# A change to a kernel

A Trainium2 kernel in raw Bass. Each change is traced through the code before it is run; then its result is given, and at the end why.

## The inputs

From the reference program:

~~~python
D_MODEL = 1024
BATCH = 1
SEQ = 256
DEPTH = 1
CONV_DIM = 512
CONV_WIDTH = 3
NSA_HEADS = 8
NSA_KV_GROUPS = 2
NSA_HPG = NSA_HEADS // NSA_KV_GROUPS
NSA_HEAD_DIM = 64
NSA_DIM = NSA_HEADS * NSA_HEAD_DIM
CMP_LEN = 32
CMP_STRIDE = 16
CMP_HIDDEN = 256
SLC_LEN = 64
SLC_TOPN = 8
SLC_FORCE_BONUS = 1e6
WINDOW = 512
NSA_QBLOCK = 64
GDN_HEADS = 4
GDN_HEAD_DIM = 128
GDN_DIM = GDN_HEADS * GDN_HEAD_DIM
GDN_CONV = 4
GDN_CHUNK = 64
N_BRANCH = 3
BRANCH_DIM = 512
IN_SPLITS = (3 * CONV_DIM, NSA_DIM, 6 * NSA_KV_GROUPS * NSA_HEAD_DIM, 3 * NSA_HEADS, 3 * GDN_DIM, GDN_DIM, GDN_HEADS, GDN_HEADS)
D_IN = 3 * CONV_DIM + NSA_DIM + 6 * NSA_KV_GROUPS * NSA_HEAD_DIM + 3 * NSA_HEADS + 4 * GDN_DIM + 2 * GDN_HEADS
MOE_GROUPS = 4
EXPERTS_PER_GROUP = 8
N_EXPERTS = MOE_GROUPS * EXPERTS_PER_GROUP
TOPK_IN_GROUP = 2
EXPERT_FF = 512
MOE_BLOCK = 256
RMS_EPS = 1e-6
NEG_INF = -1e30
DEPTH_2 = 2
CHUNK = 64
Q_BLOCK = 128
N_MIXERS = 2
EPS = 1e-6
MLA_HEADS = 16
MLA_NOPE = 64
def setup_inputs(seed=0):
    out = dict(first_inputs(seed))
    for name, value in second_inputs(seed + 1).items():
        if name != "x":
            out[name + "_2"] = value
    return out
def setup_inputs(seed=0):
    import zlib
    import numpy as np
    out = dict(_drawn_inputs(seed))
    spreads = {}
    factors = {'nsa_qk_gain': 6.034,
     'cmp_pe': 8.0,
     'gdn_out_gain': 4.513,
     'b_gate': 8.0,
     'b_router_group': 5.425,
     'b_router_expert': 4.423,
     'mla_q_norm_2': 8.0,
     'mla_kv_norm_2': 4.15,
     'ssm_conv_b_2': 15.08,
     'ssm_d_2': 10.47,
     'ssm_norm_2': 3.048}
    for name, (base, spread) in spreads.items():
        noise = np.random.default_rng([zlib.crc32(name.encode()), seed]).standard_normal(out[name].shape)
        drawn = base * np.exp(spread * noise) if base else spread * noise
        out[name] = __import__('jax').numpy.asarray(drawn.astype(out[name].dtype))
    for name, factor in factors.items():
        out[name] = (out[name] * factor).astype(out[name].dtype)
    return out
~~~

## The kernel

This version passes the check below. Parts that the changes do not touch are left out, as marked.

~~~python
import math
from contextlib import ExitStack, nullcontext
import concourse.bass as bass
import numpy as np
from concourse import mybir
F32 = mybir.dt.float32
F32R = mybir.dt.float32r
U32 = mybir.dt.uint32
I32 = mybir.dt.int32
ALU = mybir.AluOpType
MUL, ADD, SUB, MIN, MAX, POW = ALU.mult, ALU.add, ALU.subtract, ALU.min, ALU.max, ALU.pow
ACT = mybir.ActivationFunctionType
AX = mybir.AxisListType
P = 128
T = 256
NT = T // P
D = 1024
KD = D // P
UNIT = 4096
# ... lines 20 to 23 left out
class Signal:
    def __init__(self, sem):
        self.sem, self.n, self.now, self.table, self.total = sem, 0, {}, None, 1
    def up(self, *name, by=1):
        self.n += by
        if name:
            self.now[name] = self.n
        return self.sem, by
    def of(self, *name):
        return self.sem, 1 if self.table is None else self.table[name]
# ... lines 34 to 69 left out
    def of(self, *use):
        return self.pairs[self.table[use] if self.table else 0]
    def empty(self, signal, *use):
        self.now.setdefault(use, []).append(signal.last())
class Ring:
# ... lines 75 to 77 left out
        self.units, self.emptied, self.now, self.next = [], None, {}, 0
# ... lines 79 to 87 left out
    def load_beside(self, e, u):
        src, tensor, loaded = self.beside[-u - 1]
        src = src(None)
        e.dma_start(tensor[:, :].rearrange("p (k n) -> p k n", k=src.shape[1]), src).then_inc(loaded, 16)
    def load(self, e, upto, expert=None):
        while self.next < upto:
            u = self.next
            src, columns = self.units[u][0](expert), self.units[u][1]
            if u >= SLOTS and self.emptied is not None:
                e.wait_ge(*self.emptied[u - SLOTS])
            dst = self.tensor[:, u % SLOTS, 0:columns]
            if len(src.shape) == 3:
                dst = dst.rearrange("p (k n) -> p k n", k=src.shape[1])
            e.dma_start(dst, src).then_inc(self.slot_loaded[u % SLOTS], 16)
            self.next += 1
# ... lines 103 to 115 left out
        self.ring, self.hi_t, self.lo_t = ring, hi, lo
# ... lines 117 to 155 left out
        unit, view, _, _ = self.parts[n]
# ... lines 157 to 172 left out
def settle(e, ins, signal, *name):
    ins.then_inc(*signal.up(*name))
    e.wait_ge(*signal.last())
def finished(e, *stages):
    for st in stages:
# ... lines 178 to 182 left out
        ins = p.matmul(o, l, r, start=n == 0, stop=n == len(terms) - 1)
# ... lines 184 to 202 left out
def eight(ps):
    return ps.rearrange("p (n c) -> p n c", n=8)
# ... lines 205 to 229 left out
        self.moe, self.st, self.banks, self.ring, self.split, self.in_rows = moe, st, banks, ring, split, in_rows
        self.units, self.three = {}, split is not None
# ... lines 232 to 235 left out
def block(nc, A, out):
    ctx = ExitStack()
    def semaphore(name):
        return ctx.enter_context(nc.semaphore(name))
    def sb(name, shape, dt=F32, where=None):
        return (where or ctx).enter_context(nc.sbuf_tensor(name, shape, dt))
    names = ("start", "ada", "mix", "gdn", "nsa", "merge", "proj", "moe1", "moe1_over", "mla", "ffn", "ssm", "ssm_out", "moe2",
             "moe2_over", "last")
    S = {name: Stage(name, semaphore) for name in names}
    consts = Signal(semaphore("consts_made"))
# ... lines 246 to 252 left out
    banks = Banks([psum[:, n, :] for n in range(4)])
    ring_t = sb("ring", [P, SLOTS, UNIT])
    ring = Ring(ring_t, semaphore, "ring")
    places = ExitStack()
    place_w = [sb(f"place_w{n}", [P, UNIT], where=places) for n in range(2)]
# ... lines 258 to 272 left out
    hT = sb("hT", [P, KD, T])
# ... lines 274 to 294 left out
    staged_rows, where = [], {}
    for g, group in enumerate(((("norm_mix", 8), ("norm_ffn", 8), ("norm_g_2", 32), ("conv_a_w", 12), ("gdn_conv_w", 48),
# ... lines 297 to 345 left out
    kb, Z = (hT[:, 4 * n:4 * n + 4, :].rearrange("p k t -> p (k t)").rearrange("p (n c) -> p n c", n=8) for n in range(2))
# ... lines 347 to 350 left out
    ns = ExitStack()
    q = sb("q", [P, NT, 512], where=ns)
    kv = sb("kv", [P, NT, 768], where=ns)
    dist = sb("dist", [P, NT, T], where=ns)
    distc = sb("distc", [P, NT, 15], where=ns)
# ... lines 356 to 363 stand in the diff
    nsa_s2 = sb("nsa_s2", [P, 4, T], where=ns)
    h1, h2 = (nsa_s2[:, n, 0:P] for n in range(2))
    h1T = sb("h1T", [P, 4, 32], where=ns)
# ... lines 367 to 373 stand in the diff
    nsa_s = [sb(f"nsa_s{b}", [P, 4, T], where=ns) for b in range(2)] + [nsa_s2]
    nsa_pT = [dup[:, :, :, :].rearrange("p a t c -> p (a t) c"),
              kcT[:, :, :].rearrange("p a t -> p (a t)").rearrange("p (n c) -> p n c", n=8)]
    sg1 = nsq
    nsa_mx = sb("nsa_mx", [P, 12, 4], where=ns)
    nsa_den = sb("nsa_den", [P, 12, 4], where=ns)
    ns.close()
# ... lines 381 to 383 left out
    place_ns = [sb(f"place_ns{n}", [P, UNIT], where=mg) for n in range(2)]
    mg.close()
    mix.close()
    def moe_tensors(M, rows_, where):
        t, n = M.name, M.n_exp
        M.rows = rows_
        M.best, M.index = sb("best" + t, [P, NT, 8], where=where), sb("index" + t, [P, NT, 8], U32, where=where)
        M.idx, M.wts = sb("idx" + t, [P, NT, 8], where=where), sb("wts" + t, [P, NT, 4], where=where)
        M.gate, M.one = sb("gate" + t, [P, NT, n], where=where), sb("one" + t, [P, NT, n], where=where)
        M.iota, M.slots = sb("iota" + t, [P, n], where=where), sb("slots" + t, [P, P], where=where)
        M.beyond = sb("beyond" + t, [P, M.blocks, P], where=where)
        M.pos, M.some = sb("pos" + t, [P, NT, n], where=where), sb("some" + t, [P, NT, n], where=where)
        M.sel, M.selg = sb("sel" + t, [P, NT, P], where=where), sb("selg" + t, [P, NT, P], where=where)
        M.selgT = sb("selgT" + t, [P, NT * P], F32R if M.three else F32, where=where)
        if M.three:
            beyond_first = ExitStack()
            M.xg, M.midT = sb("xg" + t, [P, KD, P], where=beyond_first), sb("midT" + t, [P, M.n_k, P], where=beyond_first)
# ... lines 401 to 404 left out
            M.sil = hT[:, 0:4, :].rearrange("p k t -> p (k t)").rearrange("p (a n) -> p a n", a=2)
# ... lines 406 to 408 left out
        else:
            M.xg = hT[:, 0:4, :].rearrange("p k t -> p (k t)").rearrange("p (k c) -> p k c", k=KD)
            M.sil, M.mid = sb("sil" + t, [P, 2, 512], where=where), sb("mid" + t, [P, 2, 512], where=where)
            M.midT, M.ysb = sb("midT" + t, [P, M.n_k, P], where=where), sb("ysb" + t, [P, D], where=where)
        M.over, M.rank, M.num, M.block = (sb(s + t, [1, n], where=where) for s in ("over", "rank", "num", "block"))
        M.tf = sb("tf" + t, [1, 1 + 2 * M.most_over], where=where)
        M.tab = tables[t]
    fe = ExitStack()
    xn_ffn, ss_ffn = sb("xn_ffn", [P, NT, D], where=fe), sb("ss_ffn", [P, NT], where=fe)
# ... lines 418 to 422 left out
    moe1 = Moe("1", 32, 512, False, ROOM, MOST_OVER_GROUPED)
    moe_tensors(moe1, [xn_ffn[:, :, :]], fe)
    moe1.gain8, moe1.acc = gain_pk[:, :], x
    pos_f, kq = sb("pos_f", [NT, P], where=fe), sb("kq", [P, 2, NT, 16], where=fe)
    place_fe = [sb(f"place_fe{n}", [P, UNIT], where=fe) for n in range(2)]
# ... lines 428 to 451 left out
    mqT = hT[0:96, :, :].rearrange("p (b h) t -> p b h t", b=2)
# ... lines 453 to 489 left out
    Mt += [hT[:, k:k + 2, :].rearrange("p k t -> p (k t)")[:, 0:3 * P] for k in (4, 6)]
    y_ssm = hT[:, 0:4, :].rearrange("p k t -> p (k t)").rearrange("p (t n) -> p t n", t=NT)
# ... lines 492 to 504 left out
    moe2.gain8, moe2.acc = None, total
# ... lines 506 to 509 left out
    unit = {}
    def columns_unit(name, w, c0, n, views=None):
        unit[name] = ring.add(lambda e: rows(w[:, c0:c0 + n]), w.shape[0] // P * n)
# ... lines 513 to 517 left out
    for n, c0 in enumerate((0, 512, 1024)):
        columns_unit(("conv", n), w_in, c0, 512, feature_parts())
    for n, c0 in enumerate((O_GQ, O_GQ + 512, O_GQ + 1024, O_GZ)):
# ... lines 521 to 546 left out
    for half in range(2):
        columns_unit(("out", half), w_out, 512 * half, 512, row_parts(512))
    def expert_units(run, i, gate, up, down):
        M = run.moe
        for ch, n in enumerate(M.chunks):
            for g, w in enumerate((gate, up)):
                u = run.units[i, g, ch] = run.ring.add(lambda e, w=w, ch=ch, n=n: run.in_rows(w(e)[:, 512 * ch:512 * ch + n]), KD * n)
# ... lines 554 to 556 left out
        for k0 in range(0, M.n_k, 4):
            kn = min(4, M.n_k - k0)
            u = run.units[i, 2, k0] = run.ring.add(lambda e, k0=k0, kn=kn: rows(down(e)[128 * k0:128 * (k0 + kn), :]), kn * D)
            if run.split:
# ... lines 561 to 567 stand in the diff
            run1.units[i, g, n] = ring.add_beside(lambda _: w[n], places[i, g, n], semaphore(f"place{g}{n}_loaded"))
        else:
            run1.units[i, g, n] = ring.add(lambda _: w[n], UNIT)
    for i in range(32 // GROUP):
        for g, name in enumerate(("w_expert_gate", "w_expert_up")):
# ... lines 573 to 578 left out
    units_moe1 = len(ring.units)
# ... lines 580 to 590 left out
    for half in range(2):
        mla_out_unit(half)
    ff_chunks = [min(512, 2816 - c0) // P for c0 in range(0, 2816, 512)]
    for c, nf in enumerate(ff_chunks):
        columns_unit(("ff", 0, c), A["ffn_w_gate_2"][0], 512 * c, nf * P, feature_parts(nf))
        columns_unit(("ff", 1, c), A["ffn_w_up_2"][0], 512 * c, nf * P, feature_parts(nf))
    for c, nf in enumerate(ff_chunks):
# ... lines 598 to 618 left out
    def norm_rows_act(a, st, xn, ss, by_rows=False):
# ... lines 620 to 636 left out
    def norm_dve(v, st, xn, ss, gain, shift, h, by_rows=False, beside=None):
# ... lines 638 to 641 left out
        for k4 in (0, 4):
            v.wait_ge(*st.pe.of("hT", k4))
            ps = banks.of(st.name, "hT", k4)
            for k in range(2):
                src = ps[:, k * T:(k + 1) * T]
                if shift is None:
                    ins = v.tensor_scalar(hT[:, k4 + k, :], src, gain(k4 + k), None, MUL)
                else:
                    ins = v.tensor_scalar(hT[:, k4 + k, :], src, gain(k4 + k), shift(k4 + k), MUL, ADD)
                ins.then_inc(*st.dve.up("hT", k4))
            banks.empty(st.dve, st.name, "hT", k4)
            if h is not None:
                for k in ((0, 2) if k4 == 0 else (2, 0)):
                    two = slice(k4 + k, k4 + k + 2)
                    v.wait_ge(*st.act.of("h_hi", k4 + k))
                    v.tensor_tensor(h[1][:, two, :], hT[:, two, :], h[0][:, two, :].bitcast(F32), SUB).then_inc(*st.dve.up("h", k4))
    def norm_pe(p, st, xn, idle):
        for k4 in (0, 4):
            ps = banks.take(p, st.name, "hT", k4)
            if k4 == 0:
                constant_products(p, ps, ident, idle)
                p.wait_ge(*st.dve.of("xn"))
                p.wait_ge(*st.act.of("xn"))
            for k in range(4):
                for t in range(NT):
                    ins = p.transpose(ps[:, k * T + t * P:k * T + t * P + P], xn[:, t, (k4 + k) * P:(k4 + k + 1) * P],
                                      ident[:, :])
            ins.then_inc(*st.pe.up("hT", k4))
    def norm_turned_act(a, st, h, gain, shift):
        for k4 in (0, 4):
            a.wait_ge(*st.pe.of("hT", k4))
            ps = banks.of(st.name, "hT", k4)
            for k in (2, 3):
                a.activation(hT[:, k4 + k, :], ps[:, k * T:(k + 1) * T], ACT.Identity if shift else ACT.Copy, scale=gain(k4 + k),
                             bias=shift(k4 + k) if shift else 0.0).then_inc(*st.act.up("hT", k4))
            banks.empty(st.act, st.name, "hT", k4)
            if h is not None:
                for k in ((0, 2) if k4 == 0 else (2, 0)):
                    a.wait_ge(*(st.act if k else st.dve).of("hT", k4))
                    a.copy(h[0][:, k4 + k:k4 + k + 2, :], hT[:, k4 + k:k4 + k + 2, :]).then_inc(*st.act.up("h_hi", k4 + k))
    def by_feature_pe(p, u, h, n_tiles=4, ready=None, begin=None, idle=0):
        ps = banks.take(p, "unit", u)
# ... lines 684 to 715 left out
        for half, out_ in enumerate(outs):
# ... lines 717 to 745 left out
        v.tensor_scalar(w, y, 1.0, None, ADD).then_inc(*st.dve.up(name, "one"))
# ... lines 747 to 771 left out
    def start_sync(s):
        def load(dst, src):
            s.dma_start(dst, src).then_inc(*small.up(by=16))
# ... lines 775 to 806 left out
        st = S["start"]
        p.wait_ge(*consts.of("ident"))
        p.wait_ge(*staged_loaded.end())
        ps = banks.take(p, "start", "cols")
# ... lines 811 to 814 left out
        st = S["start"]
# ... lines 816 to 818 left out
        ps = banks.of("start", "cols")
# ... lines 820 to 824 left out
        st = S["mix"]
# ... lines 826 to 831 left out
        st = S["mix"]
# ... lines 833 to 870 left out
        st = S["mix"]
# ... lines 872 to 883 left out
        ps = banks.of("unit", u).rearrange("p (f t) -> p f t", f=4)
# ... lines 885 to 900 left out
        st = S["ada"]
        p.wait_ge(*S["start"].act.of("cond"))
        ps = banks.take(p, "ada", layer, n)
# ... lines 904 to 916 left out
        st = S["ada"]
# ... lines 918 to 923 left out
        st = S["ada"]
        p.wait_ge(*st.act.of("ada", layer, n))
        ps = banks.take(p, "ada_turned", layer, n)
# ... lines 927 to 930 left out
        st = S["ada"]
# ... lines 932 to 937 left out
        half, n = step // 6, step % 6
# ... lines 939 to 941 left out
        half, n, u, part = merge_part(r, step)
# ... lines 943 to 947 left out
        ps = banks.held_by("unit", u)
# ... lines 949 to 975 left out
        half, n, u, part = merge_part(r, step)
# ... lines 977 to 980 left out
        st = S["merge"]
# ... lines 982 to 984 left out
        if (r, half) in ((0, 1), (2, 0), (2, 1), (1, 0)):
# ... lines 986 to 990 left out
        half, n, u, part = merge_part(r, step)
# ... lines 992 to 995 left out
        st = S["merge"]
# ... lines 997 to 1039 left out
        st = S["mix"]
# ... lines 1041 to 1050 left out
        for base, sign in ((0, 1), (None, -1)):
# ... lines 1052 to 1061 left out
        st = S["gdn"]
        e = st.pe
        ps = banks.take(p, "thin")
# ... lines 1065 to 1072 left out
        for half in range(2):
# ... lines 1074 to 1084 left out
        ps = banks.take(p, "rows")
# ... lines 1086 to 1091 left out
        ps = banks.take(p, "kk")
# ... lines 1093 to 1095 left out
        ps = banks.take(p, "kq")
# ... lines 1097 to 1102 left out
        ps = banks.take(p, "LT")
        transposes(p, ps, [L[:, n, :] for n in range(8)]).then_inc(*e.up("LT"))
        ps = banks.take(p, "k")
        transposes(p, ps, [kT(n % 4, n // 4) for n in range(8)]).then_inc(*e.up("k"))
        ps = banks.take(p, "v")
        transposes(p, ps, [qkvT[:, 8 + n % 4, (n // 4) * P:(n // 4 + 1) * P] for n in range(8)]).then_inc(*e.up("v"))
        p.wait_ge(*st.dve.of("XT", 0))
        ps = banks.take(p, "X")
# ... lines 1111 to 1135 left out
        ps = banks.take(p, "U")
# ... lines 1137 to 1139 left out
        ps = banks.take(p, "WT")
# ... lines 1141 to 1144 left out
        ps = banks.take(p, "ST")
# ... lines 1146 to 1149 left out
        ps = banks.take(p, "WS")
# ... lines 1151 to 1156 left out
        ps = banks.take(p, "AU")
# ... lines 1158 to 1161 left out
        ps = banks.take(p, "oT")
# ... lines 1163 to 1165 left out
    def gdn_act(a):
        st = S["gdn"]
# ... lines 1168 to 1179 left out
        for half in range(2):
# ... lines 1181 to 1184 left out
        for half in range(2):
# ... lines 1186 to 1196 left out
        a.copy(LT[:, :, :], eight(banks.of("LT"))).then_inc(*e.up("LT"))
        banks.empty(e, "LT")
        a.wait_ge(*st.pe.of("X"))
        a.copy(X[:, :, :], eight(banks.of("X"))).then_inc(*e.up("X"))
        banks.empty(e, "X")
        for lv in range(1, 7):
            a.wait_ge(*st.pe.of("Z", lv))
            a.copy(Z[:, :, :], eight(banks.of("Z", lv))).then_inc(*e.up("Z", lv))
# ... lines 1205 to 1208 left out
        a.copy(L[:, :, :], eight(banks.of("U"))).then_inc(*e.up("U"))
# ... lines 1210 to 1217 left out
    def gdn_dve(v):
        st = S["gdn"]
# ... lines 1220 to 1232 left out
        for half in range(2):
# ... lines 1234 to 1254 left out
        v.tensor_tensor(L[:, :, :], L[:, :, :], b8.unsqueeze(2).to_broadcast([P, 8, P]), MUL).then_inc(*d.up("L"))
        v.wait_ge(*st.pe.of("kq"))
        v.tensor_tensor(atT[:, :, :], decT[:, :, :], eight(banks.of("kq")), MUL).then_inc(*d.up())
# ... lines 1258 to 1260 left out
        ps = eight(banks.of("k"))
        v.tensor_tensor(kb[:, :, :], ps, gc[:, 0, :].unsqueeze(2).to_broadcast([P, 8, P]), MUL).then_inc(*d.up())
        v.tensor_tensor(kd_[:, :, :], ps, eg[:, 1, :].unsqueeze(2).to_broadcast([P, 8, P]), MUL).then_inc(*d.up())
        banks.empty(d, "k")
        v.wait_ge(*st.pe.of("v"))
        v.tensor_tensor(vb[:, :, :], eight(banks.of("v")), b8.unsqueeze(2).to_broadcast([P, 8, P]), MUL).then_inc(*d.up())
# ... lines 1267 to 1295 left out
        v.tensor_tensor(X[:, :, :], X[:, :, :], os_[:, :].unsqueeze(2).to_broadcast([P, 8, P]), MUL).then_inc(*d.up("o"))
# ... lines 1297 to 1301 left out
    def gdn_newton(v, lv):
        st = S["gdn"]
        v.wait_ge(*st.pe.of("ZX", lv))
        if lv < 6:
            v.tensor_tensor(X[:, :, :], X[:, :, :], eight(banks.of("XZ", lv)), SUB).then_inc(*st.dve.up())
# ... lines 1307 to 1310 left out
    def attention_pe(p, st, s, pT, jobs, beside=None):
# ... lines 1312 to 1343 left out
    def attention_act(a, st, s, pT, mx, den, scale, jobs, beside=None):
# ... lines 1345 to 1365 left out
    def attention_dve(v, st, s, mx, den, scale, jobs, score, finish, beside=None):
# ... lines 1367 to 1386 left out
    class Job:
        def __init__(self, nk, queries, keys, values, **more):
            self.nk, self.queries, self.keys, self.values = nk, queries, keys, values
            self.parts = [(k0, min(P, nk - k0)) for k0 in range(0, nk, P)]
            self.br, self.t, self.h0 = more["br"], more["t"], more["h0"]
            self.ready = more.get("ready")
    nsa_units = ((q, 0, 512), (kv, 0, 512), (kv, 512, 256))
    def nsa_job(br, t, h0):
        b = br - 1
        if br == 0:
            return Job(15, lambda j: nqT[:, h0 + j, t * P:(t + 1) * P],
                       lambda j: kcT2[:, 15 * ((h0 + j) // 4):15 * ((h0 + j) // 4) + 15],
                       lambda j, c: vc[:, (h0 + j) // 4, :], br=br, t=t, h0=h0)
        return Job((t + 1) * P, lambda j: nqT[:, h0 + j, t * P:(t + 1) * P], lambda j: nkT[:, 2 * b + (h0 + j) // 4, :],
                   lambda j, c: kv[:, c, 384 + 256 * b + 64 * ((h0 + j) // 4):384 + 256 * b + 64 * ((h0 + j) // 4) + 64],
                   br=br, t=t, h0=h0)
    nsa_jobs = [nsa_job(br, t, h0) for br in range(3) for t in range(NT) for h0 in (0, 4)]
    def nsa_pool(g):
        finished(g, S["gdn"])
        g.iota(dist[:, :, :], pattern=[[P, NT], [-1, T]], base=0, channel_multiplier=1,
# ... lines 1407 to 1411 left out
        g.affine_select(out=dist[:, :, :], in_=dist[:, :, :], compare_op=ALU.is_ge, fill=BIG, base=0,
                        pattern=[[P, NT], [-1, T]], channel_multiplier=1).then_inc(*consts.up())
        g.affine_select(out=distc[:, :, :], in_=distc[:, :, :], compare_op=ALU.is_ge, fill=BIG, base=-31,
                        pattern=[[P, NT], [-16, 15]], channel_multiplier=1).then_inc(*consts.up())
# ... lines 1416 to 1421 stand in the diff
        g.wait_ge(*st.act.of("rc"))
        rsqrt_pool(g, st, rc[:, :], 1.0 / 64, "rc")
    def nsa_pe(p):
        st = S["nsa"]
        e = st.pe
        for n, (_, _, w) in enumerate(nsa_units):
# ... lines 1428 to 1434 left out
        ps = banks.take(p, "kcT")
# ... lines 1436 to 1442 left out
        ps = banks.take(p, "cmp")
# ... lines 1444 to 1454 left out
        ps = banks.take(p, "h1T")
        transposes(p, ps, [h1]).then_inc(*e.up("h1T"))
        p.wait_ge(*st.dve.of("normed"))
        for h0 in (0, 4):
            ps = banks.take(p, "nqT", h0)
            transposes(p, ps, [q[:, t, 64 * h:64 * h + 64] for h in range(h0, h0 + 4) for t in range(NT)]).then_inc(*e.up("nqT", h0))
        ps = banks.take(p, "nkT")
        transposes(p, ps, [kv[:, t, 256 + 256 * b + 64 * gr:256 + 256 * b + 64 * gr + 64]
                           for b in range(2) for gr in range(2) for t in range(NT)]).then_inc(*e.up("nkT"))
        p.wait_ge(*st.act.of("h1T"))
        ps = banks.take(p, "kc")
# ... lines 1466 to 1469 left out
        ps = banks.take(p, "kcT2")
        p.transpose(ps[0:64, 0:30], kc[:, 0, :], ident[0:30, 0:30])
        p.transpose(ps[0:15, 128:192], vcT[:, 0:15], ident[0:64, 0:64])
# ... lines 1473 to 1478 stand in the diff
        constant_products(p, ps, ident, 4)
        p.wait_ge(*st.dve.of("yn"))
        transposes(p, ps, [yn[:, t, f * P:(f + 1) * P] for f in range(4) for t in range(NT)]).then_inc(*e.up("ynT"))
    def nsa_act(a):
        st = S["nsa"]
# ... lines 1484 to 1487 left out
        for n, (dst, c0, w) in enumerate(nsa_units):
# ... lines 1489 to 1503 left out
        a.activation(h2, h2, ACT.Sigmoid, scale=2.0 * math.sqrt(2.0 / math.pi)).then_inc(*e.up("h2"))
        a.wait_ge(*st.pe.of("h1T"))
        a.copy(h1T[:, :, :].rearrange("p n c -> p (n c)"), banks.of("h1T")[:, 0:P]).then_inc(*e.up("h1T"))
# ... lines 1507 to 1516 stand in the diff
        a.copy(vcT[:, :], banks.of("kc")[0:64, 512:542]).then_inc(*e.up())
        settle(a, a.copy(kc[:, 0, :], banks.of("kc")[0:30, 0:64]), e)
        banks.empty(e, "kc")
        a.activation(kc[:, 1, :], kc[:, 0, :], ACT.Square, accum_out=rc[:, :]).then_inc(*e.up("rc"))
# ... lines 1521 to 1527 stand in the diff
        merge_step_act(a, 2, 3)
        ada_act(a, 0, 5)
        attention_act(a, st, nsa_s, nsa_pT, nsa_mx, nsa_den, 1.0, nsa_jobs, beside=merge_beside_act)
# ... lines 1531 to 1534 left out
        st = S["nsa"]
# ... lines 1536 to 1542 left out
    def nsa_norm_dve(v, buf, c0, n, gain, scale, k0):
        st = S["nsa"]
# ... lines 1545 to 1547 left out
        for t in range(NT):
            vt = heads[:, t, :].rearrange("p (n d) -> p n d", d=64)
            settle(v, v.tensor_tensor(vt, vt, rn[:, t, k0:k0 + n].unsqueeze(2).to_broadcast([P, n, 64]), MUL), d)
            if scale != 1.0:
                settle(v, v.tensor_scalar(vt, vt, scale, None, MUL), d)
            settle(v, v.tensor_tensor(vt, vt, gain.unsqueeze(1).to_broadcast([P, n, 64]), MUL), d, "normed")
    def nsa_score(v, job, ps, s):
        for j in range(4):
            v.scalar_tensor_tensor(s[:, j, :], (distc if job.br == 0 else dist)[:, job.t, 0:job.nk], -SLOPES[job.h0 + j],
                                   ps[:, j, :], MUL, ADD).then_inc(*S["nsa"].dve.up())
    def nsa_finish(v, job, ps, den):
# ... lines 1559 to 1561 left out
        settle(v, v.tensor_tensor(wgt[:, :], wgt[:, :], gates[:, job.t, 8 * job.br + job.h0:8 * job.br + job.h0 + 4], MUL), d)
        if job.br == 0:
            settle(v, v.tensor_scalar(wgt[:, :], wgt[:, :], seen[:, job.t:job.t + 1], None, MUL), d)
        for j in range(4):
            y = yn[:, job.t, 64 * (job.h0 + j):64 * (job.h0 + j) + 64]
# ... lines 1567 to 1570 left out
    def nsa_dve(v):
        st = S["nsa"]
# ... lines 1573 to 1588 left out
        for j in range(2):
            for gr in range(2):
                toks = kcT[:, 2 * j + gr, :].rearrange("p (c s) -> p s c", s=16)
                for odd in range(2):
                    r = slice(64 * odd, 64 * odd + 64)
                    for half in range(2):
                        pe_cols = colrange("cmp_pe", 16 * j + 8 * half, 16 * j + 8 * half + 8)[r, :]
                        v.tensor_tensor(fl[r, j, 8 * half:8 * half + 8, 15 * gr:15 * gr + 15], toks[r, odd:16:2, half:half + 15],
                                        pe_cols.unsqueeze(2).to_broadcast([64, 8, 15]), ADD).then_inc(*d.up("fl"))
# ... lines 1598 to 1616 left out
        v.wait_ge(*consts.of("dist"))
        attention_dve(v, st, nsa_s, nsa_mx, nsa_den, 1.0, nsa_jobs, nsa_score, nsa_finish, beside=merge_beside_dve)
# ... lines 1619 to 1625 left out
        for half in range(2):
# ... lines 1627 to 1631 left out
        for half in range(2):
# ... lines 1633 to 1635 left out
        for half in range(2):
            for n in (4, 5):
                merge_step_dve(v, 1, 6 * half + n)
        for half in range(2):
# ... lines 1640 to 1660 left out
        st = S["proj"]
        turned_pe(p, st, merged, KD, 13, lambda: finished(p, S["merge"]))
        for half in range(2):
# ... lines 1664 to 1670 left out
        st = S["proj"]
# ... lines 1672 to 1675 left out
        st = S["proj"]
        turned_dve(v, st, mT, KD)
        for half in range(2):
# ... lines 1679 to 1682 left out
            v.tensor_tensor(dst, dst, halves_of(banks.of("unit", u)), ADD).then_inc(*st.dve.up("x"))
            banks.empty(st.dve, "unit", u)
    def logits_pe(p, st, w):
        ps = banks.take(p, st.name, "logits")
        for k4 in (0, 4):
            for signal in (st.dve, st.act):
                p.wait_ge(*signal.of("hT", k4))
            for t in range(NT):
                for k in range(k4, k4 + 4):
                    ins = p.matmul(ps[:, t * 512:t * 512 + w.shape[2]], hT[:, k, t * P:(t + 1) * P], w[:, k, :],
# ... lines 1693 to 1721 left out
    def places_pe(p, st, M):
        n = M.n_exp
        ps = banks.take(p, st.name, "places")
# ... lines 1725 to 1728 left out
        product(p, ps[:, 512:512 + n], [(ones[:, :], M.some[:, 0, :]), (ones[:, :], M.some[:, 1, :])]).then_inc(*st.pe.up("places"))
    def places_dve(v, st, M, beside=None):
# ... lines 1731 to 1735 left out
        v.wait_ge(*st.pe.of("places"))
        ps = banks.of(st.name, "places")
# ... lines 1738 to 1741 left out
        banks.empty(d, st.name, "places")
        settle(v, v.tensor_scalar(M.pos[:, :, :], M.pos[:, :, :], -1.0, None, ADD), d)
    def table_dve(v, st, M, k0=0, k1=None):
        d = st.dve
        n = M.n_exp
        k1 = M.most_over if k1 is None else k1
# ... lines 1748 to 1768 left out
    def last_up(run, i):
        return run.units[i, 1, len(run.moe.chunks) - 1]
    def last_down(run, i):
        return run.units[i, 2, (run.moe.n_k - 1) // 4 * 4]
    def gather_pe(p, run, i):
        M, st = run.moe, run.st
        p.wait_ge(*st.dve.of("sel", i))
# ... lines 1776 to 1781 stand in the diff
        h, k0 = h_rows[step // 2], 4 * (step % 2)
        ps = banks.take(p, "pair", j, step)
# ... lines 1784 to 1791 left out
    def pair_step_act(a, j, step):
        M, st = moe2, S["moe2"]
# ... lines 1794 to 1797 left out
        for e in range(2):
            a.copy(M.xg_split[step // 2][:, j % 2, e, k0:k0 + 4, :],
                   banks.of("pair", j, step).rearrange("p (k e c) -> p e k c", k=4, e=2)[:, e, :, :]).then_inc(*st.act.up("xg", j))
        banks.empty(st.act, "pair", j, step)
    def pair_select_dve(v, j):
        M, st = moe2, S["moe2"]
# ... lines 1804 to 1809 left out
    def scatter_pe(p, run, i):
        M, st = run.moe, run.st
        p.wait_ge(*(st.dve.of("y_lo", i) if M.three else st.act.of("y", i)))
        for t in range(NT):
            ps = run.banks.take(p, st.name, "scatter", i, t)
            for half in range(2):
                cut = slice(half * 512, (half + 1) * 512)
# ... lines 1817 to 1819 left out
        M, st = run.moe, run.st
        p.wait_ge(*st.dve.of("mid", i, ch))
        ps = run.banks.take(p, st.name, "mid", i, ch)
# ... lines 1823 to 1826 left out
        M, st = run.moe, run.st
        p.wait_ge(*st.dve.of("selg", i))
        ps = run.banks.take(p, st.name, "selgT", i)
# ... lines 1830 to 1832 left out
    def expert_pe(p, run, i, after_gate, beside):
        M, st = run.moe, run.st
        for ch, n in enumerate(M.chunks):
            ps = run.banks.take(p, st.name, "gu", i, ch)
            for g in range(2):
                u, o = run.units[i, g, ch], ps[:, g * 512:g * 512 + n]
                if run.three and u in run.split.first:
                    p.wait_ge(*st.act.of("xg", i // 2))
# ... lines 1841 to 1846 left out
                else:
                    p.wait_ge(*st.dve.of("xg", i))
                    p.wait_ge(*run.ring.loaded(u))
                    w = run.ring.slot(u)[:, 0:KD * n].rearrange("p (k n) -> p k n", k=KD)
                    product(p, o, [(M.xg[:, k, :], w[:, k, :]) for k in range(KD)]).then_inc(*st.pe.up("unit", u))
# ... lines 1852 to 1861 left out
        ps = run.banks.take(p, st.name, "down", i)
# ... lines 1863 to 1893 left out
        M, st = run.moe, run.st
        nf = M.chunks[ch] // P
        ps = run.banks.of(st.name, "mid", i, ch)[:, 0:nf * P]
# ... lines 1897 to 1905 left out
    def expert_act(a, run, i, beside):
        M, st = run.moe, run.st
        for ch, n in enumerate(M.chunks):
            hi_after(a, run, run.units[i, 0, ch])
            a.wait_ge(*run.multiplied(run.units[i, 0, ch]))
# ... lines 1911 to 1934 left out
    def select_dve(v, run, i, e, slots):
        M, st = run.moe, run.st
        if i:
            v.wait_ge(*st.pe.of("gathered", i - 1))
        for t in range(NT):
            v.tensor_scalar(M.sel[:, t, :], slots, M.pos[:, t, bass.ds(e, 1)], None, ALU.is_equal).then_inc(*st.dve.up("sel", i))
    def gather_dve(v, run, i):
        M, st = run.moe, run.st
        d = st.dve
        v.wait_ge(*st.pe.of("gathered", i))
# ... lines 1945 to 1947 left out
        if M.gain8 is None:
            v.tensor_copy(M.xg[:, :, :], ps).then_inc(*d.up("xg", i))
        else:
            v.tensor_tensor(M.xg[:, :, :], ps, M.gain8.unsqueeze(2).to_broadcast([P, KD, P]), MUL).then_inc(*d.up("xg", i))
# ... lines 1952 to 1971 left out
    def expert_dve(v, run, i, e, slots, after_gate, after_selection=lambda: None):
# ... lines 1973 to 1980 left out
        for ch, n in enumerate(M.chunks):
# ... lines 1982 to 1988 left out
            v.wait_ge(*run.multiplied(run.units[i, 1, ch]))
# ... lines 1990 to 2088 left out
            else:
                e.nop()
    def slots_of(j):
# ... lines 2092 to 2101 stand in the diff
                for k in range(2):
                    for j in range(GROUP):
                        ins = p.matmul(ps[slots_of(j), g * 512:(g + 1) * 512], M.xg[:, 2 * q + k, slots_of(j)], w[:, j, k, :],
# ... lines 2105 to 2118 left out
        for q in range(4):
            u = run1.units[i, 2, q]
            w = ring.slot(u).rearrange("p (e n) -> p e n", e=GROUP)
            p.wait_ge(*ring.loaded(u))
            for half in range(2):
                cut = slice(half * 512, (half + 1) * 512)
# ... lines 2125 to 2128 left out
    def group_act(a, i):
        M, st = moe1, S["moe1"]
        a.wait_ge(*st.pe.of("unit", run1.units[i, 0, 3]))
# ... lines 2132 to 2135 left out
        if i:
            a.wait_ge(*st.pe.of("unit", run1.units[i - 1, 2, 3]))
# ... lines 2138 to 2144 left out
        a.wait_ge(*st.pe.of("unit", run1.units[i, 2, 3]))
        a.copy(M.ysb[:, :], banks.of("moe1", "down", i)).then_inc(*st.act.up("y", i))
        banks.empty(st.act, "moe1", "down", i)
    def four(table, i):
        return table[:, :, GROUP * i:GROUP * (i + 1)].unsqueeze(3).to_broadcast([P, NT, GROUP, ROOM])
    def group_select_dve(v, i):
        M, st = moe1, S["moe1"]
        if i:
            v.wait_ge(*st.pe.of("gathered", i - 1))
            v.wait_ge(*st.dve.of("selg", i - 1))
        sel = M.sel[:, :, :].rearrange("p t (j r) -> p t j r", j=GROUP)
        slots = M.slots[:, 0:ROOM].unsqueeze(1).to_broadcast([P, GROUP, ROOM])
        for t in range(NT):
            v.tensor_tensor(sel[:, t, :, :], slots, four(M.pos, i)[:, t, :, :], ALU.is_equal).then_inc(*st.dve.up("sel", i))
    def group_selg_dve(v, i):
# ... lines 2160 to 2162 left out
        v.wait_ge(*st.dve.of("sel", i))
        for t in range(NT):
            v.tensor_tensor(M.selg[:, t, :].rearrange("p (j r) -> p j r", j=GROUP), M.sel[:, t, :].rearrange("p (j r) -> p j r", j=GROUP),
# ... lines 2166 to 2176 stand in the diff
        v.wait_ge(*st.act.of("sil", i))
        v.wait_ge(*st.pe.of("unit", run1.units[i, 1, 3]))
        if i:
# ... lines 2180 to 2183 left out
    def groups_pe(p):
        last = 32 // GROUP - 1
        def after_gate():
            if i:
                scatter_pe(p, run1, i - 1)
# ... lines 2189 to 2192 left out
        gather_pe(p, run1, 0)
        for i in range(last + 1):
            group_pe(p, i, after_gate, lambda: i < last and gather_pe(p, run1, i + 1))
        scatter_pe(p, run1, last)
        over_pe(p, run1, over1)
    def groups_act(a):
# ... lines 2199 to 2203 left out
        over_act(a, run1, over1)
    def groups_dve(v):
# ... lines 2206 to 2208 left out
        for i in range(last + 1):
# ... lines 2210 to 2212 left out
            if i:
                scatter_dve(v, run1, i - 1)
# ... lines 2215 to 2233 left out
        over_dve(v, run1, over1, lambda: scatter_dve(v, run1, last), scatter_alone)
    def moe1_pool(g):
# ... lines 2236 to 2238 left out
               allow_small_or_imprecise_dtypes=True).then_inc(*consts.up("grp_of"))
        gates_pool(g, moe1)
        for n in range(16):
# ... lines 2242 to 2248 stand in the diff
    def moe1_act(a):
        st = S["moe1"]
        finished(a, S["proj"])
        norm_act(a, st, xn_ffn, ss_ffn)
        norm_rows_act(a, st, xn_ffn, ss_ffn, by_rows=True)
# ... lines 2254 to 2259 left out
    def moe1_dve(v):
# ... lines 2261 to 2263 left out
        norm_mean_dve(v, st, xn_ffn, ss_ffn)
        norm_dve(v, st, xn_ffn, ss_ffn, lambda k: gain_pk[:, k:k + 1], None, None, by_rows=True)
        v.wait_ge(*st.pe.of("logits"))
        settle(v, v.tensor_tensor(logits[:, :, :], halves_of(banks.of("moe1", "logits"))[:, :, 0:36],
                                  b_rout[:, :].unsqueeze(1).to_broadcast([P, NT, 36]), ADD), d)
# ... lines 2269 to 2316 left out
    def modulation_spread_dve(v, st, spread):
        for s_ in range(2):
            v.tensor_tensor(spread[:, s_, :, :], ident[:, :].unsqueeze(1).to_broadcast([P, 8, P]),
                            mod[:, 24 * s_ + 16:24 * s_ + 24].unsqueeze(2).to_broadcast([P, 8, P]), MUL).then_inc(*st.dve.up("spread", s_))
# ... lines 2321 to 2324 left out
    def gated_add(v, st, half, s_, ps, tmp):
        dst = x[:, :, 512 * half:512 * half + 512]
        v.wait_ge(*st.dve.last())
        settle(v, v.tensor_tensor(tmp, ps, gate_b[:, s_, 512 * half:512 * half + 512].unsqueeze(1).to_broadcast([P, NT, 512]), MUL), st.dve)
# ... lines 2329 to 2481 left out
    def heads_dve(v, g4):
# ... lines 2483 to 2487 left out
        for t in range(NT):
            v.tensor_copy(kcat[:, g4 % 2, t, :, 0:64], mkv[:, t, :].rearrange("p (h d) -> p h d", d=128)[:, h4:h4 + 4, 0:64]).then_inc(*st.dve.up())
            v.tensor_copy(kcat[:, g4 % 2, t, :, 64:96], lat[:, t, 640:672].unsqueeze(1).to_broadcast([P, 4, 32])).then_inc(*st.dve.up("kcat", g4))
    def mla_score(v, job, ps, s):
# ... lines 2492 to 2494 left out
        v.tensor_tensor(s[:, :, job.t * P:(job.t + 1) * P], ps[:, :, job.t * P:(job.t + 1) * P],
                        diag[:, :].unsqueeze(1).to_broadcast([P, 4, P]), ADD).then_inc(*d.up())
    def mla_finish(v, job, ps, den):
# ... lines 2498 to 2501 left out
        v.tensor_tensor(dst, ps, wgt2[:, :].unsqueeze(2).to_broadcast([P, 4, 64]), MUL).then_inc(*d.up("mout"))
# ... lines 2503 to 2716 left out
    def ssm_pe(p):
# ... lines 2718 to 2722 left out
        for signal in (st.dve, st.act):
            p.wait_ge(*signal.of("hT", 4))
# ... lines 2725 to 2783 left out
    def decays_pe(p, h):
        ps = banks.take(p, "decay", h)
        product(p, ps[:, 0:T], [(ident[:, h:h + 1].to_broadcast([P, P]), csT[:, :])]).then_inc(*S["ssm"].pe.up("decay", h))
# ... lines 2787 to 2914 left out
    def cb_dve(v):
        st = S["ssm"]
        d = st.dve
        for g0 in range(0, 4, 2):
            v.wait_ge(*st.pe.of("cb", g0))
            for g in range(g0, g0 + 2):
                src = banks.of("cb", g0)[:, (g - g0) * 512:(g - g0) * 512 + 3 * P].rearrange("p (a c) -> p a c", a=3)
                v.tensor_tensor(cb[:, g, 0:3:2, :], src[:, 0:3:2, :], upper[:, :].unsqueeze(1).to_broadcast([P, 2, P]), MUL).then_inc(*d.up())
# ... lines 2923 to 2949 left out
    def scale_z_dve(v, g):
# ... lines 2951 to 2953 left out
        v.tensor_tensor(zg, zg, ys[:, :, g:g + 1].to_broadcast([P, NT, 512]), MUL).then_inc(*st.dve.up("gated", g))
# ... lines 2955 to 3071 left out
    def moe2_pool(g):
# ... lines 3073 to 3075 left out
        g.wait_ge(*S["moe2"].dve.of("hT", 4))
# ... lines 3077 to 3079 left out
    def moe2_pe(p):
        st = S["moe2"]
        norm_pe(p, st, xn_moe, 22)
        logits_pe(p, st, w_rout[:, :, 36:44])
        for t in range(NT):
            ps = banks.take(p, "rows", t)
            transposes(p, ps, [hT[:, k, t * P:(t + 1) * P] for k in range(KD)]).then_inc(*st.pe.up("rows", t))
        places_pe(p, st, moe2)
        experts_pe(p, run2, over2)
    def moe2_act(a):
# ... lines 3090 to 3095 left out
        a.activation(moe2.wts[:, :, 3:4], eps[:, 0:1].unsqueeze(1).to_broadcast([P, NT, 1]), ACT.Exp).then_inc(*st.act.up())
# ... lines 3097 to 3121 left out
    def last_dve(v):
# ... lines 3123 to 3125 left out
        settle(v, v.tensor_tensor(total[:, :, :], total[:, :, :], gate_b[:, 1, :].unsqueeze(1).to_broadcast([P, NT, D]), MUL), d)
# ... lines 3127 to 3133 left out
        st = S["last"]
        a.wait_ge(*st.dve.of("x"))
        norm_act(a, st, total, fs)
# ... lines 3137 to 3147 stand in the diff
        ring.load(s, run1.units[31 // GROUP, 2, 3] + 1)
        for k, e, _ in over_cases(s, run1, over1):
            over1.ring.load(s, over1.units[k, 2, 0] + 1, e)
        ring.load(s, len(ring.units))
        for k, e, _ in over_cases(s, run2, over2):
            over2.ring.load(s, over2.units[k, 2, 20] + 1, e)
# ... lines 3154 to 3232 left out
~~~

## The check

Each version is built for the chip and then run in the instruction-level simulator with its race detector on. The run must end, and the outputs must be finite and agree with the reference within bounds. A version can fail by a data race, a semaphore race, a deadlock, NaN or inf, wrong values, a read of memory that it has not written, or a refusal by the build. The simulator fills memory that was never written with NaN and refuses most reads of bytes that still belong to an earlier tile.

## Change 1, to the kernel above

~~~diff
--- before.py
+++ after.py
@@ -356,8 +356,8 @@
     seen = sb("seen", [P, NT], where=ns)
     nsq = sb("nsq", [P, NT, 512], where=ns)
     rn = sb("nrn", [P, NT, 16], where=ns)
-    nqT = hT[0:64, :, :]
-    nkT = sb("nkT", [64, 4, T], where=ns)
+    nqT = hT[:, :, :]
+    nkT = sb("nkT", [P, 4, T], where=ns)
     dup = sb("dup", [P, 4, NT, P], where=ns)
     kcT = sb("kcT", [P, 4, T], where=ns)
     fl = sb("fl", [P, 2, 16, 32], where=ns)
@@ -367,7 +367,7 @@
     kc = sb("kc", [30, 2, 64], where=ns)
     vcT = sb("vcT", [64, 30], where=ns)
     rc = sb("rc", [30, 1], where=ns)
-    kcT2 = sb("kcT2", [64, 30], where=ns)
+    kcT2 = sb("kcT2", [P, 30], where=ns)
     vc = sb("vc", [15, 2, 64], where=ns)
     yn = sb("yn", [P, NT, 512], where=ns)
     wgt = sb("wgt", [P, 4], where=ns)
@@ -561,7 +561,7 @@
                 run.split.add(u, [lambda slot, k=k, kn=kn: slot[:, 0:kn * D].rearrange("p (k n) -> p k n", k=kn)[:, k:k + 1, :]
                                   for k in range(kn)])
     run1 = Run(moe1, S["moe1"], banks, ring, None, rows_pk)
-    places = {(0, 0, 0): place_ns[0], (0, 0, 1): place_ns[1], (0, 1, 2): place_w[0], (0, 1, 3): place_w[1], (0, 2, 0): place_fe[0],
+    places = {(0, 1, 0): place_ns[0], (0, 1, 1): place_ns[1], (0, 1, 2): place_w[0], (0, 1, 3): place_w[1], (0, 2, 0): place_fe[0],
               (0, 2, 1): place_fe[1]}
     def group_unit(i, g, n, w):
         if (i, g, n) in places:
@@ -1416,6 +1416,9 @@
         g.affine_select(out=seen[:, :], in_=seen[:, :], compare_op=ALU.is_ge, fill=0.0, base=-31,
                         pattern=[[P, NT]], channel_multiplier=1).then_inc(*consts.up("dist"))
         st = S["nsa"]
+        g.wait_ge(*consts.of("dist"))
+        for below in (nqT[64:P, :, :], nkT[64:P, :, :], kcT2[64:P, :]):
+            settle(g, g.memset(below, 0.0), st.pool, "zeros")
         for k0, n in ((0, 8), (8, 2), (10, 2)):
             g.wait_ge(*st.dve.of("squares", k0))
             rsqrt_pool(g, st, rn[:, :, k0:k0 + n], 1.0 / 64, "rn", k0)
@@ -1473,6 +1476,7 @@
         p.transpose(ps[0:15, 256:320], vcT[:, 15:30], ident[0:64, 0:64]).then_inc(*e.up("kcT2"))
         ada_pe(p, 0, 5)
         p.wait_ge(*st.act.of("vc"))
+        p.wait_ge(*st.pool.of("zeros"))
         attention_pe(p, st, nsa_s, nsa_pT, nsa_jobs, beside=merge_beside_pe)
         ada_turn_pe(p, 0, 5)
         ps = banks.take(p, "ynT")
@@ -1507,10 +1511,10 @@
         banks.empty(e, "h1T")
         for h0 in (0, 4):
             a.wait_ge(*st.pe.of("nqT", h0))
-            a.copy(nqT[:, h0:h0 + 4, :].rearrange("p h t -> p (h t)"), banks.of("nqT", h0)[0:64, :]).then_inc(*e.up())
+            a.copy(nqT[0:64, h0:h0 + 4, :].rearrange("p h t -> p (h t)"), banks.of("nqT", h0)[0:64, :]).then_inc(*e.up())
             banks.empty(e, "nqT", h0)
         a.wait_ge(*st.pe.of("nkT"))
-        a.copy(nkT[:, :, :].rearrange("p h t -> p (h t)"), banks.of("nkT")[0:64, :]).then_inc(*e.up())
+        a.copy(nkT[0:64, :, :].rearrange("p h t -> p (h t)"), banks.of("nkT")[0:64, :]).then_inc(*e.up())
         banks.empty(e, "nkT")
         merge_step_act(a, 2, 1)
         a.wait_ge(*st.pe.of("kc"))
@@ -1521,7 +1525,7 @@
         merge_step_act(a, 2, 2)
         a.wait_ge(*st.pe.of("kcT2"))
         ps = banks.of("kcT2")
-        a.copy(kcT2[:, :], ps[0:64, 0:30]).then_inc(*e.up())
+        a.copy(kcT2[0:64, :], ps[0:64, 0:30]).then_inc(*e.up())
         a.copy(vc[:, 0, :], ps[0:15, 128:192]).then_inc(*e.up())
         a.copy(vc[:, 1, :], ps[0:15, 256:320]).then_inc(*e.up("vc"))
         banks.empty(e, "kcT2")
@@ -1776,6 +1780,8 @@
         ps = run.banks.take(p, st.name, "xg", i)
         for k in range(KD):
             ins = product(p, ps[:, k * P:(k + 1) * P], [(h[:, t, k * P:(k + 1) * P], M.sel[:, t, :]) for t in range(NT) for h in M.rows])
+            if k == 3 and run is run1:
+                ins.then_inc(*st.pe.up("gathered_half", i))
         ins.then_inc(*st.pe.up("gathered", i))
     def pair_step_pe(p, j, step):
         M, st = moe2, S["moe2"]
@@ -2092,10 +2098,11 @@
         return slice(ROOM * j, ROOM * (j + 1))
     def group_pe(p, i, after_gate, after_up):
         M, st = moe1, S["moe1"]
-        p.wait_ge(*st.dve.of("xg", i))
         ps = banks.take(p, "moe1", "gu", i)
         for g in range(2):
             for q in range(4):
+                if g == 0 and q % 2 == 0:
+                    p.wait_ge(*st.dve.of("xg", i, q // 2))
                 u = run1.units[i, g, q]
                 w = ring.slot(u).rearrange("p (e k n) -> p e k n", e=GROUP, k=2)
                 p.wait_ge(*ring.loaded(u))
@@ -2166,11 +2173,13 @@
                             four(M.gate, i)[:, t, :, :], MUL).then_inc(*st.dve.up("selg", i))
     def group_gather_dve(v, i):
         M, st = moe1, S["moe1"]
-        v.wait_ge(*st.pe.of("gathered", i))
-        if i:
-            v.wait_ge(*st.pe.of("unit", run1.units[i - 1, 1, 3]))
-        v.tensor_tensor(M.xg[:, :, :], eight(banks.of("moe1", "xg", i)), M.gain8.unsqueeze(2).to_broadcast([P, KD, P]),
-                        MUL).then_inc(*st.dve.up("xg", i))
+        for half, name in enumerate(("gathered_half", "gathered")):
+            v.wait_ge(*st.pe.of(name, i))
+            if i and half == 0:
+                v.wait_ge(*st.pe.of("unit", run1.units[i - 1, 1, 3]))
+            k = slice(4 * half, 4 * half + 4)
+            v.tensor_tensor(M.xg[:, k, :], eight(banks.of("moe1", "xg", i))[:, k, :], M.gain8[:, k].unsqueeze(2).to_broadcast([P, 4, P]),
+                            MUL).then_inc(*st.dve.up("xg", i, half))
         banks.empty(st.dve, "moe1", "xg", i)
     def group_mid_dve(v, i):
         M, st = moe1, S["moe1"]
@@ -2242,7 +2251,7 @@
             g.memset(freq[:, n:n + 1], float(np.float32(10000.0) ** np.float32(-2.0 * n / 32))).then_inc(*consts.up("freq"))
     def moe1_pe(p):
         st = S["moe1"]
-        norm_pe(p, st, xn_ffn, 18)
+        norm_pe(p, st, xn_ffn, 27)
         logits_pe(p, st, w_rout[:, :, 0:36])
         places_pe(p, st, moe1)
         groups_pe(p)
@@ -3137,11 +3146,11 @@
     def sync(s):
         ring.load(s, SLOTS)
         start_sync(s)
-        ring.load(s, run1.units[0, 0, 2])
+        ring.load(s, run1.units[0, 0, 0])
         finished(s, S["nsa"])
         for n in range(2):
-            ring.load_beside(s, run1.units[0, 0, n])
-        ring.load(s, run1.units[0, 1, 1] + 1)
+            ring.load_beside(s, run1.units[0, 1, n])
+        ring.load(s, run1.units[0, 0, 3] + 1)
         s.wait_ge(*split.multiplied(unit["out", 1]))
         for g, n in ((1, 2), (1, 3), (2, 0), (2, 1)):
             ring.load_beside(s, run1.units[0, g, n])
~~~

### Trace

1. The hunks, in order.
 - `nqT` becomes all 128 partitions of `hT`, and `nkT` becomes `[P, 4, T]`.
 - `kcT2` becomes `[P, 30]`.
 - `place_ns` moves from units (0,0,0) and (0,0,1) to (0,1,0) and (0,1,1).
 - Pool zeroes partitions 64 to 127 of those three tensors and signals "zeros".
 - PE waits on "zeros" before attention.
 - ACT's copies are narrowed to `[0:64]`.
 - `gather_pe` signals "gathered_half" at k == 3.
 - `group_pe` waits for `xg` by halves.
 - `group_gather_dve` writes `xg` in two halves.
 - The idle count goes from 18 to 27.
 - `sync` loads follow the moved places.

2. Widened operands. `nsa_job` returns `nqT[:, h0 + j, ...]` as queries and `nkT[:, ...]` or `kcT2[:, 15*...]` as keys, so both sides now have 128 partitions starting at 0. Rows 64 to 127 are 0 on both sides, so each product adds 0 to the old sum. Both must be written, since NaN times 0 is NaN. The memsets cover `nqT[64:P, :, :]` (8×256), `nkT[64:P, :, :]` (4×256) and `kcT2[64:P, :]` (30), and ACT covers 0 to 63: nqT in two copies of four heads, then nkT and kcT2. Every element that the jobs name is written. `values` are unchanged.

3. Order of the zeros. Each memset goes through `settle(g, ..., st.pool, "zeros")`, so the name ends at the third increment, and Pool waits on each. `p.wait_ge(*st.pool.of("zeros"))` stands before `attention_pe`, so PE sees all three. ACT's low halves are covered by `p.wait_ge(*st.act.of("vc"))`: vc is ACT's last copy, after nqT, nkT and kcT2. Later "rn" values in the same semaphore rise by 3, but they are taken by name.

4. Could Pool write too early? `nqT[64:P]` lies over `kb` and `Z`, which GDN uses in `hT`. `nsa_pool` opens with `finished(g, S["gdn"])`, which precedes the memsets. The earlier `hT` readers (the h split) precede GDN's own overwriting of `hT`. nkT and kcT2 are in `ns`, as is `dist`, which Pool already writes behind the same wait. Whether a merge step still reads kb or Z after GDN is in omitted lines; the printed aliases show none. A memset into SBUF from partition 64 involves no PSUM, so it is legal for GpSimd.

5. Could "zeros" hang? Pool reaches it after GDN and `consts.of("dist")`, which Pool itself signals just above. It stands before the wait for "squares". PE's wait comes after everything that feeds "squares". No cycle results.

6. Space. An SBUF tensor with fewer partitions reserves its bytes on all 128, so `nkT` and `kcT2` cost the same as before.

7. Moved places, counts. Ring units of group 0 were (0,0,2), (0,0,3), (0,1,0), (0,1,1), then (0,2,2), (0,2,3). Now they are (0,0,0) to (0,0,3), then the same two. So `units[0, 0, 0]` has the index that `units[0, 0, 2]` had, and `units[0, 0, 3] + 1` equals the old `units[0, 1, 1] + 1`. No `u - SLOTS` wait changes its index. PE consumes them in rising order: gate q 0 to 3 from the ring, then up q 0 to 3 from place_ns and place_w. The semaphores `place10_loaded` and `place11_loaded` collide with none of `place12`, `place13`, `place20`, `place21`. All six beside units are loaded: two by `units[0, 1, n]`, four by the unchanged loop.

8. Is `place_ns` now held too long? It used to be consumed in the gate phase and is now consumed in the up phase, while ACT may write `M.sil` after gate unit 3. `place_ns` is in `mg`; `sil` is in `fe`, allocated after `mix.close()`, so addresses could overlap. The two place_ns tensors are 32 KiB side by side. They already had to avoid `xn_ffn`, `pos` and `sel`, written or read before the first gate product, and `place_fe`, whose load is not ordered after that product. Between `sel` and `place_fe` lie selg 1, selgT 1, sil 4, mid 4, midT 2 and ysb 4 KiB, plus about 1.5 KiB of small tensors: near 17.5 KiB. A 32 KiB range cannot fit there without touching `sel` or `place_fe`, so it lies outside and misses `sil`. This rests on the stack order of allocation; the exact base is in omitted lines.

9. The half gather in PSUM. Each of the four `banks` entries is 4 KiB, that is 1024 fp32 or two hardware banks. Products k = 0..3 fill columns 0 to 511, the first bank; k = 4..7 fill the second. DVE reads `eight(...)[:, 0:4, :]` after "gathered_half" while PE writes the other bank. The Trainium skill's PSUM page makes a collision a matter of bank × quadrant, so different banks run clean. It also says PSUM writes land in issue order, and the increment sits on the k == 3 matmul, so it covers k = 0..3.

10. `xg` by halves. For i = 0, half 0 writes `xg[:, 0:4]`, which lies in `hT[:, 0:4]`, just read by the logits. Those matmuls precede the gather on PE, and matmuls complete in order. For i = 1, half 0 also waits for unit (0,1,3), the last reader of `xg` in group 0; half 1 follows on DVE behind that wait. The last group, i = 32 // GROUP − 1, has the same shape. Readers use `M.xg[:, 2*q + k, ...]`: q 0, 1 read indices 0 to 3 and q 2, 3 read 4 to 7, matching waits `of("xg", i, 0)` at q = 0 and `of("xg", i, 1)` at q = 2. The up phase comes later and needs no further wait.

11. Names and banks. `up("xg", i, half)` is matched by `of("xg", i, q // 2)`. The printed `of("xg", i)` in `expert_pe` uses another run's stage. `banks.empty` follows half 1, so the bank is released after both reads. `banks.take` for "gu" now precedes the xg wait; the order of takes is unchanged, and DVE's xg work does not depend on PE's gu products. `M.gain8[:, k]` broadcasts to `[P, 4, P]`, matching both other operands.

12. Idle 27: more constant products into the bank just taken, before the transposes that overwrite it. The loop body is not printed; 22 and 13 are used elsewhere.

13. Weighing. No fault was found. The riskiest new access is Pool's early write of `nqT[64:P]` over GDN's part of `hT`, closed by `finished(g, S["gdn"])`; next is `place_ns` living into the up phase, closed by the size argument. The forecast is that the version should pass.

Verdict before the run: it passes the check (chance of passing: 87 in 100).

### Result

The version passed the check. It also gave the right result on a Trainium2 chip.

## Why change 1 passed

A near version failed with a data race:

~~~text
RaceCondition: Serialization hazard (Pool instruction with Q7 core 4 writing SBUF partitions 64-79 then Pool instruction with Q7 core 0 writing SBUF partitions 64-79): the earlier instruction is Pool instruction #52 and engine Pool is only synchronized with Pool instructions through #49 when the current instruction issues; two Q7 cores both reading, or both writing, the same 16 SBUF partitions at the same time can corrupt data and hang the Pool engine (seen on trn2 hardware). Make the Pool engine wait for the earlier instruction's completion before it issues the current one.
Earlier instruction:
[cut]
~~~

From that version to this one:

~~~diff
--- before.py
+++ after.py
@@ -1417,6 +1417,7 @@
                         pattern=[[P, NT]], channel_multiplier=1).then_inc(*consts.up("dist"))
         st = S["nsa"]
-        for rows_below in (nqT, nkT, kcT2):
-            g.memset(rows_below[64:P], 0.0).then_inc(*st.pool.up("zeros"))
+        g.wait_ge(*consts.of("dist"))
+        for below in (nqT[64:P, :, :], nkT[64:P, :, :], kcT2[64:P, :]):
+            settle(g, g.memset(below, 0.0), st.pool, "zeros")
         for k0, n in ((0, 8), (8, 2), (10, 2)):
             g.wait_ge(*st.dve.of("squares", k0))
~~~

The easiest place to break was `g.memset(below, 0.0)` on Pool, because its operands start at partition 64. In a Pool compute instruction the Q7 cores are counted from the operand's start partition, so core 0 writes partitions 64-79. An instruction starting at 0 has core 4 there.

The near version's message names exactly that pair of cores, with Pool synchronized only through #49 while #52 was the earlier instruction. Since core 4 wrote 64-79, #52 started at 0. It is likely the `affine_select` on `seen`, the last one printed before the memsets; the message names no tensor.

`g.wait_ge(*consts.of("dist"))` waits for that instruction's increment, `consts.up("dist")`, so core 4 has finished before core 0 starts. The differing lines add this wait and replace bare increments with `settle`, which makes Pool wait after each memset. After the third, that also holds back `rsqrt_pool` on `rn[:, :, k0:k0 + n]`, which starts at 0 again; what fails without it is not run.

The rule comes from the message. The Trainium skill's GPSIMD page adds that consecutive Pool instructions are no barrier between the cores.

The trace in hindsight. The forecast was right. Steps 3 and 5 quoted both deciding lines, but used them only for PE's view of the zeros and for a hang. The change of start partition from 0 to 64 on Pool was never tested; step 4 checked the memset only for GDN's data and for PSUM. The recounts hold: six ring units before and after in step 7, and 4 KiB bank entries split at column 512 in step 9. Step 4 (merge readers of `kb` and `Z`), step 8 (stack base) and step 12 (loop body) rested on left-out lines. The pass settles those doubts for the simulator, and the correct chip run supports them.

To carry over. When Pool instructions are added whose operands start at another partition than their Pool neighbours, check that Pool waits for the earlier one's completion both before the first and after the last, even if their tensors are disjoint.
